# A change to a kernel

A Trainium2 kernel in Tile for eight cores. Each change is traced through the code before it is run; then its result is given, and at the end why.

## The inputs

From the reference program:

~~~python
D_MODEL = 2048
BATCH = 1
SEQ = 256
DEPTH = 2
N_MIXERS = 3
D_FF = 4 * D_MODEL
NORM_EPS = 1e-6
ROPE_THETA = 500000.0
ROPE_FRACTION = 4
NEG_INF = -1e30
NSA_HEAD_DIM = 128
NSA_HEADS = D_MODEL // NSA_HEAD_DIM
NSA_KV_GROUPS = 4
NSA_CMP_BLOCK = 32
NSA_CMP_STRIDE = 16
NSA_SEL_BLOCK = 64
NSA_TOP_N = 16
NSA_WINDOW = 512
NSA_WIN_BLOCK = 128
NSA_QUERY_CHUNK = 64
NSA_FORCE_BONUS = 1e4
NSA_IN = (NSA_HEADS + 6 * NSA_KV_GROUPS) * NSA_HEAD_DIM + 3 * NSA_HEADS
GLA_HEADS = 4
GLA_KEY_DIM = D_MODEL // 2 // GLA_HEADS
GLA_VAL_DIM = D_MODEL // GLA_HEADS
GLA_GATE_RANK = 16
GLA_TAU = 16.0
GLA_CHUNK = 64
GLA_IN = GLA_HEADS * (2 * GLA_KEY_DIM + 2 * GLA_VAL_DIM) + GLA_GATE_RANK
SWA_HEAD_DIM = 64
SWA_HEADS = D_MODEL // SWA_HEAD_DIM
SWA_KV_HEADS = 4
SWA_WINDOW = 128
SWA_BLOCK = 128
SWA_IN = (SWA_HEADS + 2 * SWA_KV_HEADS) * SWA_HEAD_DIM
N_A = (DEPTH + N_MIXERS - 1) // N_MIXERS
N_B = (DEPTH + N_MIXERS - 2) // N_MIXERS
N_C = DEPTH // N_MIXERS
def setup_float32(seed: int = 0) -> dict:
    key = jax.random.key(0)
    keys = iter(jax.random.split(key, 32))
    def normal(shape, scale):
        return scale * jax.random.normal(next(keys), shape, jnp.float32)
    def gain(shape):
        return jnp.ones(shape, jnp.float32) + normal(shape, 0.05)
    nd = NSA_HEAD_DIM
    return {
        "x": normal((BATCH, SEQ, D_MODEL), 1.0),
        "norm_mix": gain((DEPTH, D_MODEL)),
        "norm_mlp": gain((DEPTH, D_MODEL)),
        "mlp_w_up": normal((DEPTH, D_MODEL, D_FF), D_MODEL ** -0.5),
        "mlp_w_down": normal((DEPTH, D_FF, D_MODEL), D_FF ** -0.5),
        "nsa_w_in": normal((N_A, D_MODEL, NSA_IN), D_MODEL ** -0.5),
        "nsa_w_out": normal((N_A, NSA_HEADS * nd, D_MODEL), (NSA_HEADS * nd) ** -0.5),
        "nsa_q_norm": gain((N_A, nd)),
        "nsa_k_norm": gain((N_A, 3, nd)),
        "nsa_cmp_pe": normal((N_A, 2, NSA_CMP_BLOCK, nd), 0.1),
        "nsa_cmp_w1": normal((N_A, 2, NSA_CMP_BLOCK * nd, nd), (NSA_CMP_BLOCK * nd) ** -0.5),
        "nsa_cmp_w2": normal((N_A, 2, nd, nd), nd ** -0.5),
        "gla_w_in": normal((N_B, D_MODEL, GLA_IN), D_MODEL ** -0.5),
        "gla_w_gate_up": normal((N_B, GLA_GATE_RANK, GLA_HEADS * GLA_KEY_DIM), GLA_GATE_RANK ** -0.5),
        "gla_b_gate": normal((N_B, GLA_HEADS * GLA_KEY_DIM), 0.01),
        "gla_o_norm": gain((N_B, GLA_VAL_DIM)),
        "gla_w_out": normal((N_B, GLA_HEADS * GLA_VAL_DIM, D_MODEL), (GLA_HEADS * GLA_VAL_DIM) ** -0.5),
        "swa_w_in": normal((N_C, D_MODEL, SWA_IN), D_MODEL ** -0.5),
        "swa_w_out": normal((N_C, SWA_HEADS * SWA_HEAD_DIM, D_MODEL), (SWA_HEADS * SWA_HEAD_DIM) ** -0.5),
        "swa_q_norm": gain((N_C, SWA_HEAD_DIM)),
        "swa_k_norm": gain((N_C, SWA_HEAD_DIM)),
        "swa_sinks": normal((N_C, SWA_HEADS), 0.5),
    }
def setup_float32(seed=0):
    import zlib
    import numpy as np
    out = dict(_drawn_inputs(seed))
    spreads = {}
    factors = {'nsa_q_norm': 5.045, 'nsa_k_norm': 5.561, 'gla_b_gate': 8.0, 'gla_o_norm': 3.089}
    for name, (base, spread) in spreads.items():
        noise = np.random.default_rng([zlib.crc32(name.encode()), seed]).standard_normal(out[name].shape)
        drawn = base * np.exp(spread * noise) if base else spread * noise
        out[name] = __import__('jax').numpy.asarray(drawn.astype(out[name].dtype))
    for name, factor in factors.items():
        out[name] = (out[name] * factor).astype(out[name].dtype)
    return out
def setup_inputs():
    return {k: jnp.asarray(v).astype(jnp.bfloat16) for k, v in setup_float32(0).items()}
~~~

## The kernel

This version passes the check below. Parts that the changes do not touch are left out, as marked.

~~~python
from contextlib import ExitStack
import numpy as np
import ml_dtypes
import concourse.bass as bass
from concourse import mybir
bf = mybir.dt.bfloat16
f16 = mybir.dt.float16
f32 = mybir.dt.float32
i16 = mybir.dt.int16
AF = mybir.ActivationFunctionType
OP = mybir.AluOpType
AX = mybir.AxisListType
G = [list(range(8))]
D = 2048
EPS = 1e-6
RANKS = ("core_a", "core_b", "hbm")
def input_shard_spec():
    return {
        "norm_mlp": (None, RANKS),
        "mlp_w_up": (None, None, RANKS),
        "mlp_w_down": (None, RANKS, None),
        "nsa_w_out": (None, None, RANKS),
# ... lines 23 to 53 left out
def kernel(tc, ins, outs):
    nc = tc.nc
    V, A, PE, SP, PL = nc.vector, nc.scalar, nc.tensor, nc.sync, nc.gpsimd
    c16n, cbn, c32n = _consts()
    with ExitStack() as st:
# ... lines 59 to 62 left out
        OUTER = {"big8", "wch", "xres", "pay", "payx", "gsq", "dg", "bc1", "u", "rl", "ss", "r2", "rsq2", "wo", "prt"}
        def ps(dt=f32, tag="misc"):
            return psp.tile([128, 512 if dt == f32 else 1024], dt, tag=tag, bufs=5 if tag == "acc" else 3, name="ps" + tag)
        def S(shape, dt, tag=None, bufs=None):
            cnt[0] += 1
            kw = {}
            if tag:
                kw["tag"] = tag
            if bufs:
                kw["bufs"] = bufs
            pool = sb if tag in OUTER else cur[0]
            return pool.tile(shape, dt, name=f"s{cnt[0]}", **kw)
        def mm(out, l, r, start, stop, skip=False):
            return PE.matmul(out, l, r, start=start, stop=stop, skip_group_check=skip)
        flip = [0]
        def evac(out, in_):
            flip[0] ^= 1
            if flip[0]:
                V.tensor_copy(out, in_)
            else:
                A.activation(out, in_, AF.Copy)
        def behind(load, trig):
            tc.add_manual_dep(load.ins, trig.ins.name, mybir.DependencyInfo(mybir.DependencyClass.Sync, mybir.DependencyReason.DATA), reason="load turn")
# ... lines 86 to 89 left out
        slot = V.partition_id() // 2 * 2
        slot_a = A.partition_id() // 2 * 2
        xt = S([128, 2, D], bf, "big8", 2)
        CB = S([128, 416], bf)
        C16 = S([128, 128], f16)
        C32 = S([32, 576], f32)
        VG = S([16, 128], bf)
        VR = S([32, 128], bf)
        SP.dma_start(out=xt[:, 0, :], in_=ins["x"][0, 0:128, :])
        A.dma_start(out=CB[:], in_=nc.inline_tensor(cbn, name="cb")[:, :])
        A.dma_start(out=VG[:], in_=ins["norm_mix"][0, :].rearrange("(k p) -> k p", p=128))
        A.dma_start(out=C32[:], in_=nc.inline_tensor(c32n, name="c32")[:, :])
        A.dma_start(out=C16[:], in_=nc.inline_tensor(c16n, name="c16")[:, :])
        SP.dma_start(out=xt[:, 1, :], in_=ins["x"][0, 128:256, :])
        id16 = C16[:]
        idb, msk, cmk, tri = CB[:, :128], CB[:, 128:256], CB[:, 256:288], CB[:, 288:416]
        cosq, sinq = C32[:, 0:256], C32[:, 256:512]
        cosc, sinc = C32[:, 512:527], C32[:, 528:543]
# ... lines 108 to 125 left out
        vf = S([128, 32], f32)
        GBh = [S([128, 8, 256], bf) for _ in range(2)]
        HX = [S([128, 8, 258], bf) for _ in range(2)]
        RS = [S([128, 8, 256], bf) for _ in range(2)]
        CM = S([128, 8, 32], bf)
        ES = [S([128, 8, 2], bf) for _ in range(2)]
# ... lines 132 to 136 left out
        eps1, one1 = epsc[:, 0:1], epsc[:, 1:2]
        recent = []
        def ld(out, in_, trig=None, depth=3):
            d = SP.dma_start(out=out, in_=in_)
            if len(recent) >= depth:
                behind(d, recent[-depth])
            if trig is not None:
                behind(d, trig)
            recent.append(d)
            return d
        nsa_pool = tc.sbuf_pool(name="nsa", bufs=1)
        cur[0] = nsa_pool.__enter__()
        wn = S([128, 16, 648], bf, "win", 1)
        w_in = ins["nsa_w_in"]
        def wload(dst, off, n):
            return ld(wn[:, :, dst:dst + n], w_in[0, :, bass.ds(off, n)].rearrange("(k p) c -> p k c", p=128))
# ... lines 153 to 163 left out
        def mk(n):
            return [S([128, 4096], bf, "wch", 9) for _ in range(n)]
        def up_load(ws, l, i, trig=None):
            src = ins["mlp_w_up"][l, :, :].rearrange("(r a p) f -> a p r f", a=2, p=128)[i // 2]
            dst = ws[i][:].rearrange("p (r f) -> p r f", r=4)
            for j in (0, 2):
                ld(dst[:, j:j + 2, :], src[:, 4 * (i % 2) + j:4 * (i % 2) + j + 2, :], trig)
        def dn_load(ws, l, i, trig=None):
            for j in range(2):
                o = i * 256 + j * 128
                ld(ws[i][:, j * 2048:(j + 1) * 2048], ins["mlp_w_down"][l, o:o + 128, :], trig)
        def w2d(dst, src, trig=None):
            s2 = src.rearrange("(k p) c -> p k c", p=128)
            for j in (0, 8):
                ld(dst[:, j:j + 8, :], s2[:, j:j + 8, :], trig)
        up1, dn1 = mk(4), mk(4)
        wo1 = S([128, 16, 256], bf, "wo", 1)
        RSl, GBl = [[b[:].rearrange("p r f -> p (r f)")[:, h * 1024:(h + 1) * 1024].rearrange("p (r f) -> p r f", r=8) for h in range(2)] for b in (RS[1], GBh[1])]
        with tc.collective(replica_groups=G, shared_outs=[t[:] for t in GBh + HX + RS + ES + [CM]], sems=32) as cc:
            semi = [0]
            def xchg(dst, src, kind="repeat"):
                s = cc.sems[semi[0]]
                semi[0] += 1
                pat = "R p f -> S p R f" if kind == "repeat" else "R p S f -> S p R f"
                inc = cc.remote_dma_broadcast_einops(dst.bitcast(i16), src.bitcast(i16), remote_sem=s, **{kind: pat})
                trig = cc.last_trigger
                cc.wait_inc(s, inc, acquire=[dst])
                return trig
            def rsqrt(out, in_, scale, n, bias=eps1):
                t = S([128, n], f32, f"rsq{n}", 2)
                A.activation(t[:], in_, AF.Ln, bias=bias, scale=scale)
                A.activation(out, t[:], AF.Exp, scale=-0.5)
            st.enter_context(tc.manual_schedule(engines={mybir.EngineType.PE, mybir.EngineType.Activation, mybir.EngineType.DVE}))
            ssq = S([128, 2, 2], f32)
            rs0 = S([128, 2], f32)
            h0 = S([128, 16, 256], f16, "big8", 2)
            dgx = S([128, 2, 128], f16)
            def x_stat(t):
                junk = S([128, 2, 1024], bf, "prt", 2)
                A.activation(junk[:, 0, :], xt[:, t, :1024], AF.Square, accum_out=ssq[:, t, 0:1])
                V.scalar_tensor_tensor(junk[:, 1, :], xt[:, t, 1024:], 1.0, xt[:, t, 1024:], OP.mult, OP.mult, accum_out=ssq[:, t, 1:2])
                V.tensor_scalar(ssq[:, t, 1:2], ssq[:, t, 1:2], 1.0 / D, EPS, OP.mult, OP.add)
            def x_rstd(t):
                rsqrt(rs0[:, t:t + 1], ssq[:, t, 0:1], 1.0 / D, 1, bias=ssq[:, t, 1:2])
                V.tensor_scalar(dgx[:, t, :], idb, rs0[:, t:t + 1], None, OP.mult)
            def x_mm(t, kq):
                p = ps(f32, "acc")
                for i in range(4):
                    k = kq * 4 + i
                    mm(p[:, i * 128:(i + 1) * 128], xt[:, t, k * 128:(k + 1) * 128], dgx[:, t, :], True, True)
                return p
            def x_out(t, kq, p, act):
                k0 = kq * 4
                if act:
                    for k in range(k0, k0 + 4):
                        A.activation(h0[:, k, t * 128:(t + 1) * 128], p[:, (k - k0) * 128:(k - k0 + 1) * 128], AF.Copy, scale=vg[:, k:k + 1])
                else:
                    V.tensor_tensor(h0[:, k0:k0 + 4, t * 128:(t + 1) * 128], p[:].rearrange("p (i f) -> p i f", i=4), vg[:, k0:k0 + 4].unsqueeze(2).to_broadcast([128, 4, 128]), OP.mult)
            x_stat(0)
            x_rstd(0)
            pvg = ps(bf)
            PE.transpose(pvg[:, :16], VG[:, :], idb[:16, :16])
            V.tensor_copy(vg[:], pvg[:, :16])
            pp = [x_mm(0, kq) for kq in range(4)]
            x_out(0, 0, pp[0], False)
            x_stat(1)
            x_out(0, 1, pp[1], True)
            x_rstd(1)
            x_out(0, 3, pp[3], True)
            x_out(0, 2, pp[2], False)
            pp = [x_mm(1, kq) for kq in range(4)]
            for kq in range(4):
                x_out(1, kq, pp[kq], kq == 1)
            pvr = ps(bf)
            PE.transpose(pvr[:, :32], VR[:, :], idb[:32, :32])
            V.tensor_copy(vf[:], pvr[:, :32])
            V.tensor_scalar(vf[:, 22:23], vf[:, 22:23], 128.0 ** -0.5, None, OP.mult)
            ppe = ps(bf)
            for hf in range(2):
                for e in range(2):
                    PE.transpose(ppe[hf * 64:(hf + 1) * 64, e * 16:(e + 1) * 16], pe_t[:, hf, :].rearrange("p (j e) -> p e j", e=2)[:, e, :], idb[:16, :16])
            peT = S([128, 2, 16], f32)
            V.tensor_copy(peT[:].rearrange("p e l -> p (e l)"), ppe[:, :32])
            V.tensor_copy(id32t[:], idb)
            id32 = id32t[:]
            V.tensor_scalar(hasct[:], cmk[:, 0:1], -1e29, None, OP.is_gt)
            hasc = hasct[:]
            def proj(p, i, w, c, hk, n=128):
                for k in range(16):
                    mm(p[:n, i * 256:(i + 1) * 256], w[:, k, c:c + n], hk(k), k == 0, k == 15)
            hk0 = lambda k: h0[:, k, :]
            def normrope(p, gain, out, n=256, cs=cosq, sn=sinq, m=1):
                w = m * n
                v3 = lambda ap: ap.rearrange("p (m n) -> p m n", m=m)
                bc = lambda ap: ap.unsqueeze(1).to_broadcast([32, m, n])
                raw = S([128, 512], f32, "nr_raw", 1) if w > 16 else S([128, 16], f32)
                V.tensor_scalar(raw[:, :w], p, gain, None, OP.mult)
                sq = S([128, 512], bf, "nr_sq", 1) if w > 16 else S([128, 16], bf)
                A.activation(sq[:, :w], p, AF.Square)
                t2 = S([32, 512], f32, "nr_t2", 1) if w > 16 else S([32, 16], f32)
                (PL if w == 512 else V).tensor_tensor(v3(t2[:, :w]), v3(raw[:32, :w]), bc(cs), OP.mult)
                yield
                rot = ps()
                mm(rot[:32, :w], rotm, raw[:32, :w], True, True)
                ms = ps()
                mm(ms[:, :w], onesm[:], sq[:, :w], True, True)
                r = S([128, 512], f32, "nr_r", 1) if w > 16 else S([128, 16], f32)
                A.activation(r[:, :w], ms[:, :w], AF.Ln, bias=eps1)
                A.activation(r[:, :w], r[:, :w], AF.Exp, scale=-0.5)
                t1 = S([32, 512], f32, "nr_t1", 1) if w > 16 else S([32, 16], f32)
                V.tensor_tensor(v3(t1[:, :w]), v3(rot[:32, :w]), bc(sn), OP.mult)
                V.tensor_tensor(raw[:32, :w], t2[:, :w], t1[:, :w], OP.add)
                V.tensor_tensor(out[:, :w], raw[:, :w], r[:, :w], OP.mult)
                yield
            kown = S([128, 256], f16)
            pk = ps(f32, "acc")
            proj(pk, 0, wn, 0, hk0)
            for _ in normrope(pk[:, :256], vf[:, 23:24], kown):
                pass
            KV0, KV1 = RS[0], RS[1]
            xchg(KV0[:], kown[:])
            cAB = S([128, 2, 240], bf)
            pc = ps(f32, "acc")
            proj(pc, 0, wn, 384, hk0)
            c16 = S([128, 256], f16)
            A.activation(c16[:], pc[:, :256], AF.Copy)
            pc = ps(f32, "acc")
            for e in range(2):
                for hf in range(2):
                    mm(pc[hf * 64:(hf + 1) * 64, e * 256:(e + 1) * 256], id16.rearrange("p (j e) -> p e j", e=2)[:, e, :], c16[:], True, True)
                for hf in range(2):
                    q_ = slice(hf * 64, (hf + 1) * 64)
                    pb = peT[q_, e, :].unsqueeze(1).to_broadcast([64, 15, 16])
                    V.tensor_tensor(cAB[q_, e, :].rearrange("p (a b) -> p a b", b=16), pc[q_, e * 256 + hf * 16:e * 256 + hf * 16 + 240].rearrange("p (a b) -> p a b", b=16), pb, OP.add)
            ph = ps()
            for l in range(32):
                e, lo = l // 16, l % 16
                mm(ph[:, :15], w1[:, lo, e * 128:(e + 1) * 128], cAB[:, e, :].rearrange("p (a b) -> p a b", b=16)[:, :, lo], l == 0, l == 31)
            hx = S([128, 15], f32)
            V.tensor_copy(hx[:], ph[:, :15])
            g1 = S([128, 15], f32)
            V.tensor_tensor(g1[:], hx[:], hx[:], OP.mult)
            V.tensor_scalar(g1[:], g1[:], 0.044715, 1.0, OP.mult, OP.add)
            V.tensor_tensor(g1[:], g1[:], hx[:], OP.mult)
            A.activation(g1[:], g1[:], AF.Exp, scale=2.0 * (2.0 / np.pi) ** 0.5)
            V.tensor_scalar(g1[:], g1[:], 1.0, None, OP.add)
            V.reciprocal(g1[:], g1[:])
            V.tensor_scalar(g1[:], g1[:], -1.0, 1.0, OP.mult, OP.add)
            hid = S([128, 15], bf)
            V.tensor_tensor(hid[:], g1[:], hx[:], OP.mult)
            pkc = ps()
            mm(pkc[:, :15], w2[:], hid[:], True, True)
            cmp_ = S([128, 16], f32)
            V.memset(cmp_[:], 0.0)
            V.tensor_copy(cmp_[:, :15], pkc[:, :15])
            xchg(CM[:], cmp_[:].bitcast(bf))
            kT = S([128, 2, 256], f16)
            V.tensor_copy(kT[:], KV0[:].bitcast(f16)[:, bass.ds(slot, 2), :])
            qT = S([128, 512], f16)
            pq = ps(f32, "acc")
            proj(pq, 0, wn, 128, hk0)
            proj(pq, 1, wn, 256, hk0)
            cl = S([128, 2, 16], f32)
            V.tensor_copy(cl[:], CM[:].bitcast(f32)[:, bass.ds(slot, 2), :])
            kcT = S([128, 16], f16)
            n1 = normrope(cl[:, 0, :15], vf[:, 24:25], kcT, n=15, cs=cosc, sn=sinc)
            n2 = normrope(pq[:, :], vf[:, 22:23], qT, m=2)
            next(n1)
            next(n2)
            next(n1)
            next(n2)
            pvc = ps()
            PE.transpose(pvc[:15, :128], cl[:, 1, :15], id32)
            vc = S([16, 128], bf)
            V.tensor_copy(vc[:15, :], pvc[:15, :128])
            vown = S([128, 2, 128], bf)
            zg = S([128, 2, 2, 3], f32)
            for t in range(2):
                p = ps(f32, "acc")
                for k in range(16):
                    mm(p[:, :134], h0[:, k, t * 128:(t + 1) * 128], wn[:, k, 512:646], k == 0, k == 15)
                V.tensor_copy(vown[:, t, :], p[:, :128])
                A.activation(zg[:, t].rearrange("p h j -> p (h j)"), p[:, 128:134], AF.Exp, scale=-1.0)
            xchg(KV1[:], vown[:].rearrange("p t d -> p (t d)"))
            V.tensor_scalar(zg[:], zg[:], 1.0, None, OP.add)
            w2d(wo1, ins["nsa_w_out"][0, :, :])
            for i in range(4):
                up_load(up1, 0, i)
            for i in range(4):
                dn_load(dn1, 0, i)
            qs_ = lambda h, t: qT[:, h * 256 + t * 128:h * 256 + (t + 1) * 128]
            rsc = S([128, 2, 2], f32)
            P2c = S([128, 2, 2, 16], f16)
            pcs = ps()
            for h in range(2):
                for t in range(2):
                    o = (h * 2 + t) * 16
                    mm(pcs[:, o:o + 15], qs_(h, t), kcT[:, :15], True, False)
                    mm(pcs[:, o:o + 15], idb, cmk[:, t * 16:t * 16 + 15], False, True)
            ngc = S([128, 4], f32)
            V.tensor_reduce(ngc[:], pcs[:, :64].rearrange("p (b c) -> p b c", c=16)[:, :, :15], AX.X, OP.max, negate=True)
            sc_ = S([128, 4, 15], f32)
            V.tensor_tensor(sc_[:], pcs[:, :64].rearrange("p (b c) -> p b c", c=16)[:, :, :15], ngc[:].unsqueeze(2).to_broadcast([128, 4, 15]), OP.add)
            A.activation(P2c[:].rearrange("p h t c -> p (h t) c")[:, :, :15], sc_[:], AF.Exp)
            V.tensor_reduce(rsc[:].rearrange("p t h -> p h t"), P2c[:, :, :, :15], AX.X, OP.add)
            def cmp_rest():
                fc = S([128, 2, 2], f32)
                V.tensor_tensor(fc[:], rsc[:], zg[:, :, :, 0], OP.mult)
                V.reciprocal(fc[:], fc[:])
                V.tensor_scalar(fc[:, 0, :], fc[:, 0, :], hasc, None, OP.mult)
                pct = ps(f16)
                V.tensor_tensor(P2c[:, :, :, :15], P2c[:, :, :, :15], fc[:].rearrange("p t h -> p h t").unsqueeze(3).to_broadcast([128, 2, 2, 15]), OP.mult)
                for h in range(2):
                    for t in range(2):
                        PE.transpose(pct[:15, (h * 2 + t) * 128:(h * 2 + t + 1) * 128], P2c[:, h, t, :15], id16)
                pcT = S([16, 512], f16)
                V.tensor_copy(pcT[:15, :], pct[:15, :512])
                return pcT
            def att0():
                p = ps(f32, "acc")
                for h in range(2):
                    for a in range(2):
                        o = p[:, (h * 2 + a) * 128:(h * 2 + a + 1) * 128]
                        mm(o, qs_(h, 0), kT[:, a, :128], True, False)
                        mm(o, idb, msk, False, True)
                ng = S([128, 4], f32)
                V.tensor_reduce(ng[:], p[:].rearrange("p (a k) -> p a k", a=4), AX.X, OP.max, negate=True)
                P = S([128, 4, 128], f16)
                rsw = S([128, 2, 2], f32)
                for b in range(4):
                    A.activation(P[:, b, :], p[:, b * 128:(b + 1) * 128], AF.Exp, bias=ng[:, b:b + 1], accum_out=rsw[:, b // 2, b % 2:b % 2 + 1])
                yield
                fac = S([128, 2, 2], f32)
                V.tensor_tensor(fac[:], rsw[:], zg[:, 0, :, 1:3], OP.mult)
                V.reciprocal(fac[:], fac[:])
                for b in range(4):
                    V.tensor_scalar(P[:, b, :], P[:, b, :], fac[:, b // 2, b % 2:b % 2 + 1], None, OP.mult)
                pt = ps(f16, "acc")
                for b in range(4):
                    PE.transpose(pt[:, b * 128:(b + 1) * 128], P[:, b, :], id16)
                PT = S([128, 512], f16)
                V.tensor_copy(PT[:, :256], pt[:, :256])
                A.activation(PT[:, 256:], pt[:, 256:512], AF.Copy)
                yield
                po = ps()
                for h in range(2):
                    o = po[:, h * 128:(h + 1) * 128]
                    mm(o, vc[:15, :], pcT[:15, h * 256:h * 256 + 128], True, False)
                    for a in range(2):
                        mm(o, vw_[:, a, 0, :], PT[:, (h * 2 + a) * 128:(h * 2 + a + 1) * 128], False, a == 1)
                pay = S([128, 256], bf, "pay", 2)
                V.tensor_copy(pay[:], po[:, :256])
                xchg(GBh[0][:], pay[:])
                yield
            def att1():
                ng = S([128, 2, 2], f32)
                P = S([128, 4, 256], f16)
                rsw = S([128, 2, 2], f32)
                for h in range(2):
                    p = ps(f32, "acc")
                    for a in range(2):
                        mm(p[:, a * 256:(a + 1) * 256], qs_(h, 1), kT[:, a, :], True, False)
                        mm(p[:, a * 256 + 128:(a + 1) * 256], idb, msk, False, True)
                    V.tensor_reduce(ng[:, h, :], p[:].rearrange("p (a k) -> p a k", a=2), AX.X, OP.max, negate=True)
                    for a in range(2):
                        A.activation(P[:, h * 2 + a, :], p[:, a * 256:(a + 1) * 256], AF.Exp, bias=ng[:, h, a:a + 1], accum_out=rsw[:, h, a:a + 1])
                yield
                fac = S([128, 2, 2], f32)
                V.tensor_tensor(fac[:], rsw[:], zg[:, 1, :, 1:3], OP.mult)
                V.reciprocal(fac[:], fac[:])
                PT = S([128, 2, 512], f16)
                pt = ps(f16, "acc")
                po = ps()
                for h in range(2):
                    for a in range(2):
                        V.tensor_scalar(P[:, 2 * h + a, :], P[:, 2 * h + a, :], fac[:, h, a:a + 1], None, OP.mult)
                    for b in range(4):
                        PE.transpose(pt[:, h * 512 + b * 128:h * 512 + (b + 1) * 128], P[:, 2 * h + b // 2, (b % 2) * 128:(b % 2 + 1) * 128], id16)
                    V.tensor_copy(PT[:, h, :256], pt[:, h * 512:h * 512 + 256])
                    A.activation(PT[:, h, 256:], pt[:, h * 512 + 256:h * 512 + 512], AF.Copy)
                    o = po[:, h * 128:(h + 1) * 128]
                    mm(o, vc[:15, :], pcT[:15, h * 256 + 128:h * 256 + 256], True, False)
                    for b in range(4):
                        mm(o, vw_[:, b // 2, b % 2, :], PT[:, h, b * 128:(b + 1) * 128], False, b == 3)
                pay = S([128, 256], bf, "pay", 2)
                V.tensor_copy(pay[:], po[:, :256])
                xchg(GBh[1][:], pay[:])
                yield
            a0, a1 = att0(), att1()
            next(a0)
            pcT = cmp_rest()
            next(a0)
            next(a1)
            vw_ = S([128, 2, 2, 128], bf)
            A.activation(vw_[:].rearrange("p a t d -> p a (t d)"), KV1[:, bass.ds(slot_a, 2), :], AF.Copy)
            next(a0)
            next(a1)
            xres = [S([128, 256], f32, "xres", 4) for _ in range(2)]
            pxo = ps(bf)
            for t in range(2):
                for a in range(2):
                    PE.transpose(pxo[:, t * 256 + a * 128:t * 256 + (a + 1) * 128], xo[:, t, a * 128:(a + 1) * 128], idb)
            for t in range(2):
                V.tensor_copy(xres[t][:], pxo[:, t * 256:(t + 1) * 256])
# ... lines 468 to 470 left out
            v2 = lambda ap: ap.rearrange("p (a t) -> p a t", a=2)
            def gather_h(xr, gcol, t):
                pay = S([128, 258], bf, "payx", 2)
                sq = S([128, 256], bf, "gsq", 2)
                A.activation(sq[:], xr[:], AF.Square)
                V.tensor_tensor(v2(pay[:, :256]), v2(xr[:]), vf[:, gcol:gcol + 2].unsqueeze(2).to_broadcast([128, 2, 128]), OP.mult)
                p = ps()
                for a in range(2):
                    mm(p[:, 0:1], sq[:, a * 128:(a + 1) * 128], onesb[:, 0:1], a == 0, a == 1)
                V.tensor_copy(pay[:, 256:258].bitcast(f32), p[:, :1])
                return xchg(HX[t][:], pay[:])
            def outproj(t, w, src, xold, gcol):
                pp = ps(f32, "acc")
                for m in range(2):
                    for k in range(16):
                        mm(pp[:, m * 128:(m + 1) * 128], w[:, k, m * 128:(m + 1) * 128], src[t][:, k // 2, (k % 2) * 128:(k % 2 + 1) * 128], k == 0, k == 15)
                xn_ = S([128, 256], f32, "xres", 4)
                V.tensor_tensor(xn_[:], pp[:, :256], xold[:], OP.add)
                return xn_, gather_h(xn_, gcol, t)
            def bcast(r):
                dg = S([128, 128], f32, "dg", 2)
                p = ps()
                V.tensor_scalar(dg[:], id32, r, None, OP.mult)
                mm(p[:, :128], ones32[:, :128], dg[:], True, True)
                b = S([128, 128], f32, "bc1", 4)
                A.activation(b[:], p[:, :128], AF.Copy)
                return b
            def stats(t):
                ss = S([128, 1], f32, "ss", 4)
                V.tensor_reduce(ss[:], HX[t][:, :, 256:258].bitcast(f32).rearrange("p r t -> p t r"), AX.X, OP.add)
                return ss
            def up(ws, t):
                u = S([128, 8, 128], bf, "u", 2)
                pp = [ps(f32, "acc") for _ in range(2)]
                for b in range(2):
                    for m in range(4 * b, 4 * b + 4):
                        for a in range(2):
                            for r in range(8):
                                o = (r % 4) * 1024 + m * 128
                                mm(pp[b][:, (m % 4) * 128:(m % 4 + 1) * 128], ws[2 * a + r // 4][:, o:o + 128], HX[t][:, r, a * 128:(a + 1) * 128], a == 0 and r == 0, a == 1 and r == 7)
                    rl = S([128, 512], f32, "rl", 2)
                    A.activation(rl[:], pp[b][:], AF.Relu)
                    V.tensor_tensor(u[:, 4 * b:4 * b + 4, :].rearrange("p a t -> p (a t)"), rl[:], rl[:], OP.mult)
                    yield u
                r2 = S([128, 1], f32, "r2", 2)
                V.tensor_scalar(r2[:], stats(t)[:], 1.0 / D, EPS, OP.mult, OP.add)
                V.reciprocal(r2[:], r2[:])
                yield r2
            def down(ws, u, t):
                part = S([128, 8, 256], bf, "prt", 2)
                for b in range(4):
                    p = ps(f32, "acc")
                    for i in range(4):
                        for k in range(8):
                            c = (k % 2) * 2048 + (4 * b + i) * 128
                            mm(p[:, i * 128:(i + 1) * 128], ws[k // 2][:, c:c + 128], u[:, k, :], k == 0, k == 7)
                    evac(part[:, 2 * b:2 * b + 2, :].rearrange("p a t -> p (a t)"), p[:])
                return xchg(RS[t][:], part[:], "rearrange")
            def down_tok(ws, u, t):
                part = S([128, 8, 256], bf, "prt", 2)
                for b in range(4):
                    p = ps(f32, "acc")
                    for k in range(8):
                        c = (k % 2) * 2048 + b * 512
                        mm(p[:], u[:, k, :], ws[k // 2][:, c:c + 512], k == 0, k == 7)
                    evac(part[:, 2 * b:2 * b + 2, :].rearrange("p a t -> p (a t)"), p[:])
                return xchg(RS[t][:], part[:], "rearrange")
            def down_last(ws, u, fh):
                part = S([128, 8, 128], bf, "prt", 2)
                for b in range(2):
                    p = ps(f32, "acc")
                    for k in range(8):
                        c = (k % 2) * 2048 + b * 1024
                        mm(p[:], u[:, k, :], ws[k // 2][:, c:c + 1024].rearrange("p (r h f) -> p h r f", r=4, h=2)[:, fh], k == 0, k == 7)
                    evac(part[:, 4 * b:4 * b + 4, :].rearrange("p a t -> p (a t)"), p[:])
                return xchg(RSl[fh], part[:], "rearrange")
            def total(t):
                p = ps()
                for r in range(8):
                    mm(p[:, :256], idb, RS[t][:, r, :], r == 0, r == 7)
                return p
            def rs_sum(t, r2b, xold):
                p = total(t)
                xn_ = S([128, 256], f32, "xres", 4)
                V.tensor_tensor(v2(xn_[:]), v2(p[:, :256]), r2b[:].unsqueeze(1).to_broadcast([128, 2, 128]), OP.mult)
                V.tensor_tensor(xn_[:], xn_[:], xold[:], OP.add)
                return xn_
            x1, x2, x3 = [None, None], [None, None], [None, None]
            x1[0], _ = outproj(0, wo1, GBh, xres[0], 16)
            g = up(up1, 0)
            next(g)
            x1[1], tx = outproj(1, wo1, GBh, xres[1], 16)
            u0 = next(g)
            r2b0 = bcast(next(g)[:])
            wgq = S([128, 16, 256], bf, "big8", 2)
            wgk = S([128, 16, 256], bf, "big8", 2)
            wg = S([128, 16, 528], bf, "win", 1)
            wgu = S([33, 256], bf)
            glr = [S([33, 128], bf) for _ in range(2)]
            for w_ in [wgu] + glr:
# ... lines 571 to 573 left out
            KD = [S([128, 2, 16, 32], bf) for _ in range(2)]
# ... lines 575 to 582 left out
            ld(wgu[32:33, :], ins["gla_b_gate"][0:1, :], tx)
            w2d(wgk, gw[0, :, bass.ds(grp * 256 + 1024, 256)], tx)
            w2d(wgq, gw[0, :, bass.ds(grp * 256, 256)], tx)
            w2d(wg[:, :, 0:256], gw[0, :, bass.ds(pid * 256 + 2048, 256)], tx)
            w2d(wg[:, :, 256:512], gw[0, :, bass.ds(pid * 256 + 4112, 256)], tx)
            wo2 = S([128, 16, 256], bf, "wo", 1)
            w2d(wo2, ins["gla_w_out"][0, :, :], tx)
            up2, dn2 = mk(4), mk(4)
            up_load(up2, 1, 0)
            down(dn1, u0, 0)
            g = up(up1, 1)
            next(g)
            u1 = next(g)
            r2b1 = bcast(next(g)[:])
            x2[0] = rs_sum(0, r2b0, x1[0])
            gather_h(x2[0], 20, 0)
            down(dn1, u1, 1)
            CL = 40.0 * 16.0
            kk = S([128, 2, 8, 32], f32)
            cends = S([128, 2, 8], f32)
            vv = S([128, 2, 256], bf)
            def fm(t, p, w, cols, n=128):
                for i, c in enumerate(cols):
                    for k in range(16):
                        mm(p[:n, i * 128:(i + 1) * 128], w[:, k, c:c + n], HX[t][:, k // 2, (k % 2) * 128:(k % 2 + 1) * 128], k == 0, k == 15)
            def gla(t):
                T = lambda tag, n=256: S([128, n], f32, f"g{tag}", 1)
                rg = S([128, 1], f32)
                rsqrt(rg[:], stats(t)[:], 1.0 / D, 1)
                rgb = bcast(rg[:])
                bank1, bank2 = ps(f32, "acc"), ps(f32, "acc")
                fm(t, bank2[:, 256:384], wg, (512,), 16)
                V.tensor_tensor(glr[t][:16, :], bank2[:16, 256:384], rgb[:16, :], OP.mult)
                fm(t, bank1, wgk, (0, 128))
                yield
                pz = ps()
                for a in range(2):
                    mm(pz[:, a * 128:(a + 1) * 128], wgu[:, a * 128:(a + 1) * 128], glr[t][:], True, True)
                lg = T("lg")
                A.activation(lg[:], pz[:, :256], AF.Abs)
                A.activation(lg[:], lg[:], AF.Exp, scale=-1.0)
                A.activation(lg[:], lg[:], AF.Ln, bias=one1)
                z2 = T("z")
                V.scalar_tensor_tensor(z2[:], pz[:, :256], 0.0, lg[:], OP.min, OP.subtract)
                cum = T("cum")
                V.tensor_tensor_scan(cum[:], seg[:], z2[:], 0.0, OP.mult, OP.add)
                fm(t, bank1[:, 256:512], wgq, (0, 128))
                kq = T("kq", 512)
                V.tensor_tensor(kq[:].rearrange("p (b t) -> p b t", b=4), bank1[:].rearrange("p (b t) -> p b t", b=4), rgb[:].unsqueeze(1).to_broadcast([128, 4, 128]), OP.mult)
                yield
# ... lines 633 to 651 left out
                F = S([128, 2, 4, nj], f32)
# ... lines 653 to 663 left out
                if t:
                    KA = S([128, 2, 16, 32], bf)
                    for I in range(4):
                        (PL if I == 0 else V).tensor_tensor(KA[:, :, 4 * I:4 * I + 4, :], kk[:, :, 0:4, :], F[:, :, I, 0:4].unsqueeze(3).to_broadcast([128, 2, 4, 32]), OP.mult)
                yield
                for k in range(16):
                    mm(bank2[:, :256], HX[t][:, k // 2, (k % 2) * 128:(k % 2 + 1) * 128], wg[:, k, 0:256], k == 0, k == 15)
                A.activation(vv[:, t, :], bank2[:, :256], AF.Copy, scale=rg[:])
                yield
                pr = ps(f32, "acc")
                fm(t, pr, wg, (256, 384))
                r_ = T("r")
                V.tensor_tensor(v2(r_[:]), v2(pr[:, :256]), rgb[:].unsqueeze(1).to_broadcast([128, 2, 128]), OP.mult)
                er = T("er")
                A.activation(er[:], r_[:], AF.Exp, scale=-1.0)
                V.tensor_scalar(er[:], er[:], 1.0, None, OP.add)
                V.reciprocal(er[:], er[:])
                gs = T("gs")
                for a in range(2):
                    sl = slice(a * 128, (a + 1) * 128)
                    V.scalar_tensor_tensor(gs[:, sl], r_[:, sl], vf[:, 27 + a:28 + a], er[:, sl], OP.mult, OP.mult)
                yield
                pa = ps()
                ks = [KD[0]] if t == 0 else [KA, KD[1]]
# ... lines 688 to 709 left out
                V.tensor_tensor(og[:], po[:, :256], gs[:], OP.mult)
                yield
                sh = S([128, 1], f32)
                sg = S([128, 2], f32)
                V.tensor_copy(sg[:], ES[t][:].bitcast(f32)[:, bass.ds(slot, 2), 0])
                V.tensor_tensor(sh[:], sg[:, 0:1], sg[:, 1:2], OP.add)
                rh = S([128, 1], f32)
                rsqrt(rh[:], sh[:], 1.0 / 512, 1)
                rb = bcast(rh[:])
                pay = S([128, 256], bf, "pay", 2)
                V.tensor_tensor(v2(pay[:]), v2(og[:]), rb[:].unsqueeze(1).to_broadcast([128, 2, 128]), OP.mult)
                xchg(GBh[t][:], pay[:])
                yield
            etot = S([128, 2], f32)
            ga, gb = gla(0), gla(1)
            next(ga)
            next(ga)
            x2[1] = rs_sum(1, r2b1, x1[1])
            tx = gather_h(x2[1], 20, 1)
            for i in range(1, 4):
                up_load(up2, 1, i, tx if i == 1 else None)
            for i in range(4):
                dn_load(dn2, 1, i)
            next(ga)
            next(ga)
            next(ga)
            next(gb)
            next(ga)
            next(gb)
            next(ga)
            next(gb)
            next(ga)
            next(gb)
            next(gb)
            def x3t(x):
                p = ps()
                for a in range(2):
                    PE.transpose(p[:, a * 128:(a + 1) * 128], x[:, a * 128:(a + 1) * 128], id32)
                xt_ = S([128, 256], f32, "x3t", 2)
                V.tensor_copy(xt_[:], p[:, :256])
                return xt_
            def final(t, r2, x3T):
                p = total(t)
                pay = S([128, 256], bf, "pay", 2)
                V.scalar_tensor_tensor(pay[:], p[:, :256], r2[:, 0:1], x3T[:], OP.mult, OP.add)
                xchg(GBh[t][:], pay[:])
                SP.dma_start(out=outs[0][0, t * 128:(t + 1) * 128, :].rearrange("p (r f) -> p r f", r=8), in_=GBh[t][:])
            x3[0], _ = outproj(0, wo2, GBh, x2[0], 18)
            next(gb)
            next(gb)
            next(gb)
            g = up(up2, 0)
            next(g)
            x3[1], _ = outproj(1, wo2, GBh, x2[1], 18)
            u0 = next(g)
            r20 = next(g)
            xT0 = x3t(x3[0])
            down_tok(dn2, u0, 0)
            g = up(up2, 1)
            next(g)
            u1 = next(g)
            r21 = next(g)
            xT1 = x3t(x3[1])
            down_last(dn2, u1, 0)
            final(0, r20, xT0)
            down_last(dn2, u1, 1)
            for fh in range(2):
                p = ps()
                for r in range(8):
                    mm(p[:, :128], idb, RSl[fh][:, r, :], r == 0, r == 7)
                pay = S([128, 128], bf, "payl", 2)
                V.scalar_tensor_tensor(pay[:], p[:, :128], r21[:, 0:1], xT1[:, fh * 128:(fh + 1) * 128], OP.mult, OP.add)
                xchg(GBl[fh], pay[:])
                SP.dma_start(out=outs[0][0, 128:256, :].rearrange("p (r h f) -> p h r f", r=8, h=2)[:, fh], in_=GBl[fh])
            gla_pool.__exit__(None, None, None)
~~~

## The check

Each version is built for the chip and then run in the instruction-level simulator with its race detector on. The run must end, and the outputs must be finite and agree with the reference within bounds. A version can fail by a data race, a semaphore race, a deadlock, NaN or inf, wrong values, a read of memory that it has not written, or a refusal by the build. The simulator fills memory that was never written with NaN and refuses most reads of bytes that still belong to an earlier tile. Tile gives a tile its slot at its first write; tiles of one tag take their slots in the order in which the code first writes them, while other ready work may be reordered; a deadlock over slots is found when the kernel is built. The race detector takes semaphore waits and drains, with what follows from them, as order. Queue order serves between TensorE's matmuls and transposes, except in the row-tile case below; on another engine it does not order a compute instruction's write after an earlier compute instruction's read, whatever the distance. It also counts as data races, when nothing orders them, two engines on one PSUM bank and 32-partition quadrant, reads included; two matmuls from different row tiles of one tiling mode into one bank and quadrant; and two Pool instructions in which different Q7 cores both read or both write the same 16 partitions, the cores being counted from each operand's start partition. A wait on an engine's compute instruction covers its earlier compute instructions. Most reads of SBUF or PSUM bytes last written under another tensor's name are refused, padding included.

## Change 1, to the kernel above

~~~diff
--- before.py
+++ after.py
@@ -203,9 +203,6 @@
                 A.activation(junk[:, 0, :], xt[:, t, :1024], AF.Square, accum_out=ssq[:, t, 0:1])
                 V.scalar_tensor_tensor(junk[:, 1, :], xt[:, t, 1024:], 1.0, xt[:, t, 1024:], OP.mult, OP.mult, accum_out=ssq[:, t, 1:2])
                 V.tensor_scalar(ssq[:, t, 1:2], ssq[:, t, 1:2], 1.0 / D, EPS, OP.mult, OP.add)
-            def x_rstd(t):
-                rsqrt(rs0[:, t:t + 1], ssq[:, t, 0:1], 1.0 / D, 1, bias=ssq[:, t, 1:2])
-                V.tensor_scalar(dgx[:, t, :], idb, rs0[:, t:t + 1], None, OP.mult)
             def x_mm(t, kq):
                 p = ps(f32, "acc")
                 for i in range(4):
@@ -220,20 +217,24 @@
                 else:
                     V.tensor_tensor(h0[:, k0:k0 + 4, t * 128:(t + 1) * 128], p[:].rearrange("p (i f) -> p i f", i=4), vg[:, k0:k0 + 4].unsqueeze(2).to_broadcast([128, 4, 128]), OP.mult)
             x_stat(0)
-            x_rstd(0)
+            rsqrt(rs0[:, 0:1], ssq[:, 0, 0:1], 1.0 / D, 1, bias=ssq[:, 0, 1:2])
+            x_stat(1)
+            V.tensor_scalar(dgx[:, 0, :], idb, rs0[:, 0:1], None, OP.mult)
+            rsqrt(rs0[:, 1:2], ssq[:, 1, 0:1], 1.0 / D, 1, bias=ssq[:, 1, 1:2])
             pvg = ps(bf)
             PE.transpose(pvg[:, :16], VG[:, :], idb[:16, :16])
             V.tensor_copy(vg[:], pvg[:, :16])
             pp = [x_mm(0, kq) for kq in range(4)]
             x_out(0, 0, pp[0], False)
-            x_stat(1)
+            V.tensor_scalar(dgx[:, 1, :], idb, rs0[:, 1:2], None, OP.mult)
             x_out(0, 1, pp[1], True)
-            x_rstd(1)
+            x_out(0, 2, pp[2], False)
             x_out(0, 3, pp[3], True)
-            x_out(0, 2, pp[2], False)
             pp = [x_mm(1, kq) for kq in range(4)]
-            for kq in range(4):
-                x_out(1, kq, pp[kq], kq == 1)
+            x_out(1, 0, pp[0], False)
+            x_out(1, 1, pp[1], False)
+            x_out(1, 3, pp[3], True)
+            x_out(1, 2, pp[2], False)
             pvr = ps(bf)
             PE.transpose(pvr[:, :32], VR[:, :], idb[:32, :32])
             V.tensor_copy(vf[:], pvr[:, :32])
@@ -295,47 +296,31 @@
                     q_ = slice(hf * 64, (hf + 1) * 64)
                     pb = peT[q_, e, :].unsqueeze(1).to_broadcast([64, 15, 16])
                     V.tensor_tensor(cAB[q_, e, :].rearrange("p (a b) -> p a b", b=16), pc[q_, e * 256 + hf * 16:e * 256 + hf * 16 + 240].rearrange("p (a b) -> p a b", b=16), pb, OP.add)
+            qT = S([128, 512], f16)
+            pq = ps(f32, "acc")
+            proj(pq, 0, wn, 128, hk0)
             ph = ps()
             for l in range(32):
                 e, lo = l // 16, l % 16
                 mm(ph[:, :15], w1[:, lo, e * 128:(e + 1) * 128], cAB[:, e, :].rearrange("p (a b) -> p a b", b=16)[:, :, lo], l == 0, l == 31)
-            hx = S([128, 15], f32)
-            V.tensor_copy(hx[:], ph[:, :15])
+            proj(pq, 1, wn, 256, hk0)
+            n2 = normrope(pq[:, :], vf[:, 22:23], qT, m=2)
             g1 = S([128, 15], f32)
-            V.tensor_tensor(g1[:], hx[:], hx[:], OP.mult)
+            A.activation(g1[:], ph[:, :15], AF.Square)
             V.tensor_scalar(g1[:], g1[:], 0.044715, 1.0, OP.mult, OP.add)
-            V.tensor_tensor(g1[:], g1[:], hx[:], OP.mult)
-            A.activation(g1[:], g1[:], AF.Exp, scale=2.0 * (2.0 / np.pi) ** 0.5)
+            V.tensor_tensor(g1[:], g1[:], ph[:, :15], OP.mult)
+            A.activation(g1[:], g1[:], AF.Exp, scale=-2.0 * (2.0 / np.pi) ** 0.5)
             V.tensor_scalar(g1[:], g1[:], 1.0, None, OP.add)
             V.reciprocal(g1[:], g1[:])
-            V.tensor_scalar(g1[:], g1[:], -1.0, 1.0, OP.mult, OP.add)
             hid = S([128, 15], bf)
-            V.tensor_tensor(hid[:], g1[:], hx[:], OP.mult)
+            V.tensor_tensor(hid[:], g1[:], ph[:, :15], OP.mult)
             pkc = ps()
             mm(pkc[:, :15], w2[:], hid[:], True, True)
             cmp_ = S([128, 16], f32)
             V.memset(cmp_[:], 0.0)
             V.tensor_copy(cmp_[:, :15], pkc[:, :15])
             xchg(CM[:], cmp_[:].bitcast(bf))
-            kT = S([128, 2, 256], f16)
-            V.tensor_copy(kT[:], KV0[:].bitcast(f16)[:, bass.ds(slot, 2), :])
-            qT = S([128, 512], f16)
-            pq = ps(f32, "acc")
-            proj(pq, 0, wn, 128, hk0)
-            proj(pq, 1, wn, 256, hk0)
-            cl = S([128, 2, 16], f32)
-            V.tensor_copy(cl[:], CM[:].bitcast(f32)[:, bass.ds(slot, 2), :])
-            kcT = S([128, 16], f16)
-            n1 = normrope(cl[:, 0, :15], vf[:, 24:25], kcT, n=15, cs=cosc, sn=sinc)
-            n2 = normrope(pq[:, :], vf[:, 22:23], qT, m=2)
-            next(n1)
             next(n2)
-            next(n1)
-            next(n2)
-            pvc = ps()
-            PE.transpose(pvc[:15, :128], cl[:, 1, :15], id32)
-            vc = S([16, 128], bf)
-            V.tensor_copy(vc[:15, :], pvc[:15, :128])
             vown = S([128, 2, 128], bf)
             zg = S([128, 2, 2, 3], f32)
             for t in range(2):
@@ -346,26 +331,36 @@
                 A.activation(zg[:, t].rearrange("p h j -> p (h j)"), p[:, 128:134], AF.Exp, scale=-1.0)
             xchg(KV1[:], vown[:].rearrange("p t d -> p (t d)"))
             V.tensor_scalar(zg[:], zg[:], 1.0, None, OP.add)
+            next(n2)
+            kT = S([128, 2, 256], f16)
+            V.tensor_copy(kT[:], KV0[:].bitcast(f16)[:, bass.ds(slot, 2), :])
+            cl = S([128, 2, 16], f32)
+            V.tensor_copy(cl[:], CM[:].bitcast(f32)[:, bass.ds(slot, 2), :])
+            kcT = S([128, 16], f16)
+            n1 = normrope(cl[:, 0, :15], vf[:, 24:25], kcT, n=15, cs=cosc, sn=sinc)
+            next(n1)
             w2d(wo1, ins["nsa_w_out"][0, :, :])
             for i in range(4):
                 up_load(up1, 0, i)
             for i in range(4):
                 dn_load(dn1, 0, i)
             qs_ = lambda h, t: qT[:, h * 256 + t * 128:h * 256 + (t + 1) * 128]
-            rsc = S([128, 2, 2], f32)
-            P2c = S([128, 2, 2, 16], f16)
-            pcs = ps()
-            for h in range(2):
-                for t in range(2):
-                    o = (h * 2 + t) * 16
-                    mm(pcs[:, o:o + 15], qs_(h, t), kcT[:, :15], True, False)
-                    mm(pcs[:, o:o + 15], idb, cmk[:, t * 16:t * 16 + 15], False, True)
-            ngc = S([128, 4], f32)
-            V.tensor_reduce(ngc[:], pcs[:, :64].rearrange("p (b c) -> p b c", c=16)[:, :, :15], AX.X, OP.max, negate=True)
-            sc_ = S([128, 4, 15], f32)
-            V.tensor_tensor(sc_[:], pcs[:, :64].rearrange("p (b c) -> p b c", c=16)[:, :, :15], ngc[:].unsqueeze(2).to_broadcast([128, 4, 15]), OP.add)
-            A.activation(P2c[:].rearrange("p h t c -> p (h t) c")[:, :, :15], sc_[:], AF.Exp)
-            V.tensor_reduce(rsc[:].rearrange("p t h -> p h t"), P2c[:, :, :, :15], AX.X, OP.add)
+            def cmp_first():
+                rsc = S([128, 2, 2], f32)
+                P2c = S([128, 2, 2, 16], f16)
+                pcs = ps()
+                for h in range(2):
+                    for t in range(2):
+                        o = (h * 2 + t) * 16
+                        mm(pcs[:, o:o + 15], qs_(h, t), kcT[:, :15], True, False)
+                        mm(pcs[:, o:o + 15], idb, cmk[:, t * 16:t * 16 + 15], False, True)
+                ngc = S([128, 4], f32)
+                V.tensor_reduce(ngc[:], pcs[:, :64].rearrange("p (b c) -> p b c", c=16)[:, :, :15], AX.X, OP.max, negate=True)
+                sc_ = S([128, 4, 15], f32)
+                V.tensor_tensor(sc_[:], pcs[:, :64].rearrange("p (b c) -> p b c", c=16)[:, :, :15], ngc[:].unsqueeze(2).to_broadcast([128, 4, 15]), OP.add)
+                A.activation(P2c[:].rearrange("p h t c -> p (h t) c")[:, :, :15], sc_[:], AF.Exp)
+                V.tensor_reduce(rsc[:].rearrange("p t h -> p h t"), P2c[:, :, :, :15], AX.X, OP.add)
+                return rsc, P2c
             def cmp_rest():
                 fc = S([128, 2, 2], f32)
                 V.tensor_tensor(fc[:], rsc[:], zg[:, :, :, 0], OP.mult)
@@ -451,9 +446,15 @@
                 yield
             a0, a1 = att0(), att1()
             next(a0)
+            next(n1)
+            pvc = ps()
+            PE.transpose(pvc[:15, :128], cl[:, 1, :15], id32)
+            vc = S([16, 128], bf)
+            V.tensor_copy(vc[:15, :], pvc[:15, :128])
+            next(a1)
+            rsc, P2c = cmp_first()
+            next(a0)
             pcT = cmp_rest()
-            next(a0)
-            next(a1)
             vw_ = S([128, 2, 2, 128], bf)
             A.activation(vw_[:].rearrange("p a t d -> p a (t d)"), KV1[:, bass.ds(slot_a, 2), :], AF.Copy)
             next(a0)
@@ -508,15 +509,14 @@
                             for r in range(8):
                                 o = (r % 4) * 1024 + m * 128
                                 mm(pp[b][:, (m % 4) * 128:(m % 4 + 1) * 128], ws[2 * a + r // 4][:, o:o + 128], HX[t][:, r, a * 128:(a + 1) * 128], a == 0 and r == 0, a == 1 and r == 7)
-                    rl = S([128, 512], f32, "rl", 2)
-                    A.activation(rl[:], pp[b][:], AF.Relu)
-                    V.tensor_tensor(u[:, 4 * b:4 * b + 4, :].rearrange("p a t -> p (a t)"), rl[:], rl[:], OP.mult)
+                    V.scalar_tensor_tensor(u[:, 4 * b:4 * b + 4, :].rearrange("p a t -> p (a t)"), pp[b][:], 0.0, pp[b][:], OP.max, OP.mult)
                     yield u
+            def r2_of(t):
                 r2 = S([128, 1], f32, "r2", 2)
                 V.tensor_scalar(r2[:], stats(t)[:], 1.0 / D, EPS, OP.mult, OP.add)
                 V.reciprocal(r2[:], r2[:])
-                yield r2
-            def down(ws, u, t):
+                return r2
+            def down(ws, u, t, between=None):
                 part = S([128, 8, 256], bf, "prt", 2)
                 for b in range(4):
                     p = ps(f32, "acc")
@@ -524,6 +524,8 @@
                         for k in range(8):
                             c = (k % 2) * 2048 + (4 * b + i) * 128
                             mm(p[:, i * 128:(i + 1) * 128], ws[k // 2][:, c:c + 128], u[:, k, :], k == 0, k == 7)
+                    if b == 2 and between:
+                        between()
                     evac(part[:, 2 * b:2 * b + 2, :].rearrange("p a t -> p (a t)"), p[:])
                 return xchg(RS[t][:], part[:], "rearrange")
             def down_tok(ws, u, t):
@@ -561,7 +563,6 @@
             next(g)
             x1[1], tx = outproj(1, wo1, GBh, xres[1], 16)
             u0 = next(g)
-            r2b0 = bcast(next(g)[:])
             wgq = S([128, 16, 256], bf, "big8", 2)
             wgk = S([128, 16, 256], bf, "big8", 2)
             wg = S([128, 16, 528], bf, "win", 1)
@@ -589,14 +590,6 @@
             w2d(wo2, ins["gla_w_out"][0, :, :], tx)
             up2, dn2 = mk(4), mk(4)
             up_load(up2, 1, 0)
-            down(dn1, u0, 0)
-            g = up(up1, 1)
-            next(g)
-            u1 = next(g)
-            r2b1 = bcast(next(g)[:])
-            x2[0] = rs_sum(0, r2b0, x1[0])
-            gather_h(x2[0], 20, 0)
-            down(dn1, u1, 1)
             CL = 40.0 * 16.0
             kk = S([128, 2, 8, 32], f32)
             cends = S([128, 2, 8], f32)
@@ -609,9 +602,9 @@
                 T = lambda tag, n=256: S([128, n], f32, f"g{tag}", 1)
                 rg = S([128, 1], f32)
                 rsqrt(rg[:], stats(t)[:], 1.0 / D, 1)
-                rgb = bcast(rg[:])
                 bank1, bank2 = ps(f32, "acc"), ps(f32, "acc")
                 fm(t, bank2[:, 256:384], wg, (512,), 16)
+                rgb = bcast(rg[:])
                 V.tensor_tensor(glr[t][:16, :], bank2[:16, 256:384], rgb[:16, :], OP.mult)
                 fm(t, bank1, wgk, (0, 128))
                 yield
@@ -676,8 +669,9 @@
                 V.tensor_tensor(v2(r_[:]), v2(pr[:, :256]), rgb[:].unsqueeze(1).to_broadcast([128, 2, 128]), OP.mult)
                 er = T("er")
                 A.activation(er[:], r_[:], AF.Exp, scale=-1.0)
-                V.tensor_scalar(er[:], er[:], 1.0, None, OP.add)
-                V.reciprocal(er[:], er[:])
+                V.tensor_scalar(er[:], er[:], 1e30, None, OP.min)
+                A.activation(er[:], er[:], AF.Ln, bias=one1)
+                A.activation(er[:], er[:], AF.Exp, scale=-1.0)
                 gs = T("gs")
                 for a in range(2):
                     sl = slice(a * 128, (a + 1) * 128)
@@ -722,9 +716,22 @@
                 yield
             etot = S([128, 2], f32)
             ga, gb = gla(0), gla(1)
+            g = up(up1, 1)
+            next(g)
+            u1 = next(g)
+            r2b = [None, None]
+            def mid0():
+                r2 = [r2_of(t) for t in range(2)]
+                for t in range(2):
+                    r2b[t] = bcast(r2[t][:])
+            down(dn1, u0, 0, mid0)
+            def mid1():
+                x2[0] = rs_sum(0, r2b[0], x1[0])
+                gather_h(x2[0], 20, 0)
+            down(dn1, u1, 1, mid1)
             next(ga)
             next(ga)
-            x2[1] = rs_sum(1, r2b1, x1[1])
+            x2[1] = rs_sum(1, r2b[1], x1[1])
             tx = gather_h(x2[1], 20, 1)
             for i in range(1, 4):
                 up_load(up2, 1, i, tx if i == 1 else None)
@@ -733,12 +740,12 @@
             next(ga)
             next(ga)
             next(ga)
+            next(ga)
             next(gb)
             next(ga)
             next(gb)
             next(ga)
             next(gb)
-            next(ga)
             next(gb)
             next(gb)
             def x3t(x):
@@ -762,13 +769,13 @@
             next(g)
             x3[1], _ = outproj(1, wo2, GBh, x2[1], 18)
             u0 = next(g)
-            r20 = next(g)
+            r20 = r2_of(0)
             xT0 = x3t(x3[0])
             down_tok(dn2, u0, 0)
             g = up(up2, 1)
             next(g)
             u1 = next(g)
-            r21 = next(g)
+            r21 = r2_of(1)
             xT1 = x3t(x3[1])
             down_last(dn2, u1, 0)
             final(0, r20, xT0)
~~~

### Trace

1. Hunks in order.
- `x_rstd` is inlined and reordered around `x_stat(1)`. It touches `ssq`, `rs0`, `dgx`, tag `rsq1`, and the engine choice of `x_out`.
- Compression: `qT`/`pq` move up, `hx` goes, and `g1` is built from `ph` in PSUM with the sign of the exponent flipped.
- `kT`, `cl` and `n1` move below the `KV1` exchange.
- The compressed scores become `cmp_first`, called after `next(a1)`; `vc` moves between `next(a0)` and `next(a1)`.
- `up`: the `rl` tile goes, and one Vector instruction reads `pp[b]` twice. `r2_of` replaces the third yield.
- `down` gains `between`; both up halves now precede both downs, with `mid0` and `mid1` inside.
- `gla`: `bcast` comes after one `fm`, and the reciprocal becomes Ln and Exp. The `next` order changes.

2. Start. Do the engine orders cross? Scalar runs Square t0, Ln, Exp, Square t1, Ln, Exp. Vector runs the two statistics of t0, those of t1, then `dgx[:, 0, :]`. Each Ln needs `ssq[:, t, 1:2]`, which Vector writes ahead of any instruction that waits on Scalar. The `prt` tag holds two `junk` tiles and `rsq1` holds two `t` tiles, so all four find slots. There is no cycle.

3. `x_mm(0, 0..3)` takes four of five `acc` slots, and `x_mm(1, 0)` takes the fifth. `x_mm(1, 1)` needs the bank of `pp[0]`, read by `x_out(0, 0, pp[0], False)`, which stands earlier in Vector order. `dgx[:, 1, :]` is written before `x_mm(1, 0)` reads it. Each bank has one evacuating engine.

4. Compression. Does `pq`, opened before `ph`, lose a partial sum? `proj(pq, 0, ...)` ends with k=15 before the 32 `ph` matmuls, and `ph` is of tag `misc`, a different bank. `proj(pq, 1, ...)` starts with first_mm on columns 256:512. That clears bits, not data, and columns 0:256 are complete.

5. Algebra of `g1`: the old form is 1 - 1/(1+exp(z)), the new form 1/(1+exp(-z)), which is the same number. The operands are `A.activation(g1[:], ph[:, :15], AF.Square)`, then `V.tensor_tensor(g1[:], g1[:], ph[:, :15], OP.mult)`. The Vector instruction has one PSUM input and one SBUF input. The Scalar and Vector reads of the `ph` bank are separated by the dependency through `g1`. `hid` likewise has a single PSUM input.

6. `n2`: the first `next` runs after the `CM` exchange and reads `pq`; the second runs after the `KV1` exchange and writes `qT`. `att0` reads `qT` later. `kT` reads `KV0` after its own `wait_inc`, and `cl` reads `CM` after its own. `kcT` is written by the second `next(n1)`, ahead of `cmp_first`.

7. Attention by trips. `next(a0)` takes one `acc` bank, `next(n1)` takes `rot` and `ms` from `misc`, and `pvc` is the third. `next(a1)` takes two `acc` banks. `pcs` needs the slot of `rot`, whose reader `t1` is already issued. The second `next(a0)` takes `pt`. `pcT`, `vc` and `vw_` all exist before the third `next(a0)`. `rsc` and `P2c` are bound before `cmp_rest()` is called, so the closures resolve.

8. `up`. The deciding new line is `V.scalar_tensor_tensor(u[:, 4 * b:4 * b + 4, :]..., pp[b][:], 0.0, pp[b][:], OP.max, OP.mult)`. Where do its inputs live? `pp = [ps(f32, "acc") for _ in range(2)]`, and `ps` allocates from `psp`, a 512-column fp32 bank which matmuls write; TensorE writes only PSUM. Input one is `pp[b]` in PSUM and input two is the same bank. The 0.0 is an immediate.

9. Is that legal? The Trainium skill, under PSUM, says a VectorE instruction may take at most one tensor input from PSUM; with two, trn2 reads the second as zeros and reports no error. Pointer scalars and the match pairs are excepted, and this is neither. That both operands name the same bytes gives no exception, since the rule counts tensor inputs. The removed code obeyed it: `A.activation(rl[:], pp[b][:], AF.Relu)` brought the data to SBUF, and the multiplication took `rl` twice. The line runs for b=0 and b=1, for t=0 and 1, in both layers, with no branch around it.

10. Consequence if it executes by that rule: max(p, 0) times 0 gives `u` = 0. Every `down` then sends zero partial sums, `total` is 0, and `x2` equals `x1`. The MLP contribution vanishes in both layers; the values stay finite and wrong. If the operand rule is enforced when the instruction is built, the kernel never runs. The Trainium skill does not say which check of the build enforces it.

11. Remaining tags. `u` has two slots, and `u0` and `u1` are both live until their downs, so two suffice. `r2` has two: `mid0` makes both and then broadcasts both. `bc1` has four: `r2b[0]`, `r2b[1]`, and `rgb` of each `gla` call; the later `rb` tiles reuse the first two after `rs_sum` has read them.

12. `between` at b=2: `mid1` has PE run `total(0)`, which waits for `RS[0]`. Every core sends that at the end of `down(dn1, u0, 0, mid0)`, before its own wait, so the wait can be met. `stats(0)` in `mid0` reads `HX[0]` before `gather_h(x2[0], 20, 0)` replaces it. The exchange count is unchanged, so the 32 semaphores still serve.

13. `gla` interleaving: `ga` gets 2+6 = 8 calls as before and `gb` gets 5+3 = 8. The single-slot `g` tags favour `ga` running ahead, as it now does. Lines in the middle of `gla` are left out. `er` is clamped to 1e30 before Ln. `rgb` is written before `glr` reads it.

14. Weighing. Orders, slots, exchanges and the activation algebra close. The one fault is certain on every schedule: two PSUM tensor inputs on one Vector instruction. An illegal operand is met first when the instruction is built, so the forecast is a refusal; if the build lets it through, the zeroed second input would give wrong values instead. Some chance remains that neither the builder nor the simulator applies the rule.

Verdict before the run: the build refuses it (chance of passing: 27 in 100).

### Result

The version was refused by the build.

~~~text
AssertionError: scalar_tensor_tensor: in0 and in1 cannot both be in PSUM; an instruction reads at most one non-scalar input from PSUM (copy one to SBUF first)
~~~

## Trying a fix

Steps 8 and 9 found this fault: the message's `in0` and `in1` are both `pp[b][:]` in `up`. A repair can bring the data to SBUF through `rl` before the product. The other printed two-tensor Vector instructions have at most one PSUM input.

~~~diff
--- before.py
+++ after.py
@@ -510,5 +510,7 @@
                                 o = (r % 4) * 1024 + m * 128
                                 mm(pp[b][:, (m % 4) * 128:(m % 4 + 1) * 128], ws[2 * a + r // 4][:, o:o + 128], HX[t][:, r, a * 128:(a + 1) * 128], a == 0 and r == 0, a == 1 and r == 7)
-                    V.scalar_tensor_tensor(u[:, 4 * b:4 * b + 4, :].rearrange("p a t -> p (a t)"), pp[b][:], 0.0, pp[b][:], OP.max, OP.mult)
+                    rl = S([128, 512], f32, "rl", 2)
+                    A.activation(rl[:], pp[b][:], AF.Relu)
+                    V.tensor_tensor(u[:, 4 * b:4 * b + 4, :].rearrange("p a t -> p (a t)"), rl[:], rl[:], OP.mult)
                     yield u
             def r2_of(t):
~~~

Scalar alone reads `pp[b]`, and Vector squares `rl` from SBUF, so no Vector input is in PSUM. The two `rl` slots and their space existed in the passing kernel, and each product follows its Relu, so no cycle arises. The risk is a fault hidden until now: the moved `between` calls, the new `gla` order or the Ln and Exp of `er`. None was found in the printed lines, which outweighs that risk. Chance of passing: 82 in 100.

The patched version passed the check.

The run confirms that the patched version builds and passes with the rest of change 1 in place; it was not run on a chip. The patch cures the fault. It gives up one part of the change: `up` again uses the `rl` tile, a Scalar Relu and a Vector product, in both layers. The reordered attention, the `between` calls and the Ln and Exp of `er` passed together, so no hunk is proven alone.

## Why change 1 failed

The rule that decides is that one Vector instruction reads at most one non-scalar input from PSUM. The message states it, and so does the PSUM page of the Trainium skill. Reading the same bytes twice is no exception. Before the change the Scalar Relu into `rl` protected these lines: the product then took both inputs from SBUF.

The build refuses this version, so no program exists and nothing reaches a chip.

The trace in hindsight. The forecast was right. Steps 8 and 9 decided it, and both hold. Recounted: `ga` has 2+6 and `gb` 5+3 calls, both 8, and the `misc` tag's three slots go to `rot`, `ms` and `pvc` before `pcs`.

The doubt left open in steps 10 and 14, whether the build enforces the rule, is settled: it does. The values described in step 10 were not run. Step 13 left the unprinted middle of `gla` unjudged. The patched version keeps the other hunks, so the orders, slots and algebra weighed in steps 2 to 7 and 11 to 13 passed the check together, though none was tested alone.

To carry over. When a change fuses a PSUM evacuation into a two-tensor Vector instruction, find the memory of each tensor input: at most one may be PSUM, even when both are the same tile.
